# A change to a kernel

A Trainium2 kernel in raw Bass. Each change is traced through the code before it is run; then its result is given, and at the end why.

## The inputs

From the reference program:

~~~python
D_MODEL = 1024
BATCH = 1
SEQ = 512
DEPTH = 1
DEC_BATCH = 8
DEC_SEQ = 4
PAST_LEN = 2048
PAGE_SIZE = 128
HEAD_DIM = 64
HEADS_PER_GROUP = 8
DIL_GROUPS = ((128, 1), (512, 4), (2048, 16))
N_DIL = len(DIL_GROUPS)
N_ATTN_HEADS = N_DIL * HEADS_PER_GROUP
ATTN_WIDTH = N_ATTN_HEADS * HEAD_DIM
ATTN_OUT = HEADS_PER_GROUP * HEAD_DIM
ROT_DIM = HEAD_DIM // 4
ROPE_THETA = 500000.0
QUERY_BLOCK = 128
CONV_WIDTH = D_MODEL
CONV_K = 3
N_EXPERT_GROUPS = 4
EXPERTS_PER_GROUP = 4
TOP_K_IN_GROUP = 2
D_EXPERT = 512
RMS_EPS = 1e-6
IN_COLS = 3 * CONV_WIDTH + 3 * ATTN_WIDTH + 2 * D_MODEL
kernel_name = 'hybrid_conv_dilattn_hmoe_step'
~~~

The reference program's inputs, by name, type and shape:

~~~text
x_prompt: float32 [1, 512, 1024]
x_sample: float32 [8, 4, 1024]
cache_k1: float32 [1, 8, 128, 8, 64]
cache_v1: float32 [1, 8, 128, 8, 64]
cache_k2: float32 [1, 8, 512, 8, 64]
cache_v2: float32 [1, 8, 512, 8, 64]
cache_k3: float32 [1, 8, 2048, 8, 64]
cache_v3: float32 [1, 8, 2048, 8, 64]
state_conv: float32 [1, 8, 2, 1024]
c_prompt: float32 [1, 1024]
c_sample: float32 [8, 1024]
norm1_g: float32 [1, 1024]
norm2_g: float32 [1, 1024]
normf_g: float32 [1024]
w_ada: float32 [1, 1024, 6144]
b_ada: float32 [1, 6144]
w_in: float32 [1, 1024, 9728]
conv_w: float32 [1, 3, 1024]
w_conv_out: float32 [1, 1024, 1024]
w_attn_out: float32 [1, 512, 1024]
w_o: float32 [1, 1024, 1024]
w_rg: float32 [1, 1024, 4]
b_rg: float32 [1, 4]
w_re: float32 [1, 1024, 16]
b_re: float32 [1, 16]
w1: float32 [1, 4, 4, 1024, 512]
w3: float32 [1, 4, 4, 1024, 512]
w2: float32 [1, 4, 4, 512, 1024]
~~~

## The kernel

This version passes the check below. Parts that the changes do not touch are left out, as marked.

~~~python
from contextlib import ExitStack
import concourse.bass as bass
from concourse import mybir
F32 = mybir.dt.float32
F32R = mybir.dt.float32r
BF16 = mybir.dt.bfloat16
U16 = mybir.dt.uint16
I32 = mybir.dt.int32
ALU = mybir.AluOpType
ACT = mybir.ActivationFunctionType
AX = mybir.AxisListType
P = 128
D = 1024
KC = D // P
SEQ = 512
DEC_B, DEC_T = 8, 4
NS = DEC_B * DEC_T
NT = SEQ + NS
HALF = NT // 2
TILES = SEQ // P
# ... lines 21 to 24 left out
WINDOWS = (128, 512, 2048)
# ... lines 26 to 28 left out
NE, DE = 16, 512
FC = DE // P
TS = 96
# ... lines 32 to 35 left out
MAX_PAIRS = (MAX_TILES + 1) // 2
XTILES = 2 * MAX_PAIRS + 1
ZROW = XTILES * TS - 1
GROUPS32 = TG * 2 * MAX_PAIRS
TABLE = 32
# ... lines 41 to 52 left out
RING = 4
# ... lines 54 to 57 left out
ADA_AT = {4 * i + 3: nb for i, nb in enumerate(ADA_MID)}
SLOTS_B = 2 * 9
# ... lines 60 to 62 left out
UNITS = TILES
KEYS_P = SEQ + 2 * P
KEYS_S = 2 * SEQ + P + GROUPS * NS
# ... lines 66 to 71 stand in the diff
           state_conv, c_prompt, c_sample, norm1_g, norm2_g, normf_g, w_ada, b_ada, w_in, conv_w,
           w_conv_out, w_attn_out, w_o, w_rg, b_rg, w_re, b_re, w1, w3, w2,
           k_ident, k_tri, k_small, k_ropec, k_ropes, k_maskp, k_masks,
# ... lines 75 to 81 left out
    y_rows = nc.dram_tensor("y_rows", [XTILES * TS, D], F32, kind="Internal").ap()
    base = -(-nc.sbuf_base // 64) * 64
    top = nc.sbuf_top
    class Region:
        def __init__(self, at):
            self.at = at
        def __call__(self, name, shape, dt=F32):
            n = 2 if dt in (BF16, U16) else 4
            for s in shape[1:]:
                n *= s
            t = nc.alloc_sbuf_tensor_at(name, shape, dt, offset=self.at)
            self.at += -(-n // 32) * 32
            assert self.at <= top, (name, self.at, top)
            return t
    keep = Region(base)
    ident = keep("ident", [P, P])
# ... lines 98 to 102 left out
    prow = Region(keep.at)("prow", [9 * KC, 3, P])
# ... lines 104 to 107 left out
    stat = keep("stat", [P, 8])
    rstd = keep("rstd", [P, 8])
# ... lines 110 to 112 left out
    adar = Region(yb_at)("adar", [P, RING, 2, BLOCK])
    yb = keep("yb", [P, KC, NT])
    hHi = keep("hHi", [P, KC, NT], F32R)
    hraw = Region(keep.at)("hraw", [P, KC, NT])
# ... lines 117 to 124 left out
    r = Region(oT_at)
# ... lines 126 to 128 left out
    r = Region(c_region)
# ... lines 130 to 137 left out
    r = Region(keep.at)
# ... lines 139 to 157 left out
    r = Region(rope_at)
# ... lines 159 to 163 left out
    r = Region(keep.at)
# ... lines 165 to 177 left out
    ltok = Region(pTs_at)("ltok", [2 + 2 * DEC_B, D])
    r = Region(kTs_at)
# ... lines 180 to 185 left out
    zrow = Region(top - 2048 - 64)("zrow", [P, D // 2])
    ybHi = Region(toks_at)("ybHi", [P, KC, NT], F32R)
    ybLo = Region(yb_at)("ybLo", [P, KC, NT], F32R)
    r = Region(c_region)
# ... lines 190 to 198 left out
    r = Region(x2_at)
    x2 = r("x2", [P, TILES + 1, D])
# ... lines 201 to 206 left out
    r = Region(toks_at)
    toks = r("toks", [NS, 3, D])
# ... lines 209 to 218 left out
    sloti = r("sloti", [P, 2, 5], I32)
# ... lines 220 to 222 left out
    tab = r("tab", [1, TABLE + 4], I32)
    r = Region(h2_at)
# ... lines 225 to 234 left out
    upto = Region(r.at)("upto", [P, NE, NE])
    cmpt = r("cmpt", [1, TABLE, NE])
    eidf = r("eidf", [1, TABLE + 16])
    assert r.at <= toks_at
    r = Region(oT_at)
# ... lines 240 to 245 stand in the diff
    hid = r("hid", [P, TG, P])
    hT = r("hT", [P, FC, TS])
    yq = r("yq", [P, 2, TG, DQ])
    gate4 = r("gate4", [P, DQ])
    assert r.at <= oT_at + 3 * KC * DE * 4 + (TILES + 1) * D * 4
    r.at = oT_at + 3 * KC * DE * 4 + (TILES + 1) * D * 4
    e13_1 = r("e13_1", [P, 2, KC, DE])
    h2T_at = r.at
    e2_1 = r("e2_1", [P, FC, D])
    e2_1_end = r.at
    assert r.at <= h2T_at + KC * NT * 4
    r = Region(h2_at)
    xg = r("xg", [P, 2, TG, DQ])
    xg_end = r.at
    yev = Region(tokt_at)("yev", [TS, D])
# ... lines 261 to 264 left out
    r = Region(base + P * 4)
    gwq = Region(r.at)("gwq", [P, TG, DQ])
    gw = r("gw", [TS, D])
    diag = Region(r.at)("diag", [P, 2, P])
    place = r("place", [TS, NT])
    slotq = r("slotq", [P, 2, 5])
    piece = r("piece", [P, 2, TG], I32)
# ... lines 272 to 277 stand in the diff
    assert r.at <= oT_at - 64
    r = Region(h2T_at)
    xaT = r("xaT", [P, KC, NT])
# ... lines 281 to 286 left out
    slotr = r("slotr", [P, 2, 5], I32)
# ... lines 288 to 293 left out
    hd = Region(e2_1_end)("hd", [P, 3, GROUPS32])
    r = Region(xg_end)
    lo4 = r("lo4", [P, 2, 5, P])
    msk = r("msk", [P, 2, 5, GROUPS32])
    wv = r("wv", [P, 2, 5, GROUPS32])
    tv = r("tv", [P, 2, 5, GROUPS32])
# ... lines 300 to 306 stand in the diff
    psum = nc.alloc_psum_tensor("psum", [P, 8, 512], F32)
    BANK_S, BANK_O, BANK_KV, BANK_MISC = 2, 5, 6, 7
    score = [psum[:, BANK_S + 2 * h:BANK_S + 2 * h + 2, :].rearrange("p b n -> p (b n)") for h in range(2)]
    mixed_o = psum[:, BANK_O, 2 * P:3 * P]
    turned = psum[:, 4:8, :].rearrange("p b n -> p (b n)")
    def first_y(g):
# ... lines 313 to 319 stand in the diff
    wao = w_attn_out[0].rearrange("(k p) n -> p k n", p=P)
    wgc = win[:, :, COL_GC:COL_GC + D]
    wga = win[:, :, COL_GA:COL_GA + D]
# ... lines 323 to 325 left out
    w2_v = w2[0].rearrange("g e (p t) f -> (g e) p (t f)", t=FC)
# ... lines 327 to 335 left out
    def half_source(w_v, e, half):
        n = w_v.shape[2] // 2
        return w_v[bass.ds(e, 1)].rearrange("e p f -> (e p) f")[:, n * half:n * half + n]
# ... lines 339 to 349 left out
    def branch_source(j, cols):
        if j == 0:
            return wco[:, :, cols], wraw[:, 0]
        if j == 2:
            return wao[:, :, cols], wraw[:, 2, 0:AC]
        return (wgc if j == 1 else wga)[:, :, cols], wraw[:, j]
# ... lines 356 to 358 left out
    SHIFTS = []
    for g in (2, 1):
# ... lines 361 to 363 left out
        for b in range(DEC_B):
            for kv in range(1 if g == 2 else 2):
                for i in range(parts):
                    src = caches[g][kv][0, b, DEC_T + i * n:DEC_T + (i + 1) * n].rearrange("r h d -> (r h d)")
                    dst = sample_kv[g][kv][0, b, i * n:(i + 1) * n].rearrange("r h d -> (r h d)")
                    SHIFTS.append((dst.rearrange("(x y) -> x y", x=64), src.rearrange("(x y) -> x y", x=64)))
    for kv in range(2):
        src = caches[0][kv][0, :, DEC_T:].rearrange("b r h d -> b (r h d)")
        dst = sample_kv[0][kv][0, :, 0:WINDOWS[0] - DEC_T].rearrange("b r h d -> b (r h d)")
        SHIFTS.append((dst.rearrange("b (x y) -> x b y", x=16), src.rearrange("b (x y) -> x b y", x=16)))
# ... lines 374 to 395 left out
    slot_of = {s: i for i, s in enumerate(dec_slots)}
# ... lines 397 to 412 left out
    def unit_at(G, slot):
        c, r_ = divmod(G - SLOTS_B, SLOTS_B)
# ... lines 415 to 420 left out
    with ExitStack() as ctx:
# ... lines 422 to 440 left out
        sqrt_done = sem("sqrt_done")
# ... lines 442 to 503 left out
        late_in = sem("late_in")
# ... lines 505 to 545 left out
        ye_ev = sem("ye_ev")
        ye_out = [sem("ye_out0"), sem("ye_out1")]
        yg_in = [sem(f"yg_in{k}") for k in range(TILES + 1)]
        f_mix = sem("f_mix")
        f_gate = sem("f_gate")
        y_pe = sem("y_pe")
        piece_done = sem("piece_done")
        f_sq = sem("f_sq")
        f_y = sem("f_y")
# ... lines 555 to 577 left out
        def _(sp):
            sp.dma_start(ident[:, :], k_ident).then_inc(cst_in, 16)
# ... lines 580 to 593 left out
            def cache_units(m):
                for w in range(2 * K_UNITS):
# ... lines 596 to 608 left out
                    dst = kvr[:, w % 2, :, 0:512 * n]
                    if n == 2:
                        dst = dst.rearrange("p b (r n) -> p b r n", r=2)
                    sp.dma_start(dst, cache_source(w)).then_inc(kv_in[w % 2], 16)
# ... lines 613 to 618 left out
            for m in range(RING, C0):
# ... lines 620 to 632 left out
                if m < SHIFTS_AB + RING:
                    dst, src = SHIFTS[m - RING]
                    sp.dma_start(dst, src).then_inc(shift_out, 16)
                if m in ZERO_AT:
# ... lines 637 to 641 left out
                    zdst = y_rows[TS * n0:TS * n1].rearrange("(p r) (o n) -> p (r o) n", p=TS, o=2)
                    zsrc = zrow[0:TS, :].rearrange("p (o n) -> p o n", o=1)
                    sp.dma_start(zdst, zsrc.to_broadcast([TS, 2 * (n1 - n0), D // 2])).then_inc(xz_out, 16)
            for m in range(C0, C0 + RING):
                sp.wait_ge(lo_done, m - RING + 1)
                src, dst = branch_source(m - C0, slice(0, P))
                sp.dma_start(dst, src).then_inc(raw_in[m % RING], 16)
                cache_units(m)
            def shift_v3(b, j):
                n = (WINDOWS[2] - DEC_T) // 4
                src = cache_v3[0, b, DEC_T + j * n:DEC_T + (j + 1) * n].rearrange("b r h d -> (b r h d)")
                dst = v3_s[0, b, j * n:(j + 1) * n].rearrange("b r h d -> (b r h d)")
                sp.dma_start(dst.rearrange("(x y) -> x y", x=64), src.rearrange("(x y) -> x y", x=64))\
                    .then_inc(shift_out, 16)
            with sp.Fori(0, KC - 1) as f:
                for j in range(RING):
                    shift_v3(bass.ds(f, 1), j)
                    sp.wait_ge(lo_done, 4 * f + (C0 + j + 1))
                    src, dst = branch_source(j, bass.ds(f * P + P, P))
                    sp.dma_start(dst, src).then_inc(raw_in[j], 16)
            for m in range(D0, N_P):
                sp.wait_ge(lo_done, m - RING + 1)
                sp.dma_start(wraw[:, m % RING], piece_source(m)).then_inc(raw_in[m % RING], 16)
                if m == D0 + RING - 1:
                    sp.wait_ge(grp, 2 * (D0 - 1))
                    for a in (0, 2):
                        sp.dma_start(x2[:, a:a + 2, :], xall_v[:, a:a + 2, :]).then_inc(xr_in, 16)
                if m == D0 + RING + 1:
# ... lines 670 to 672 left out
                    sp.dma_start(toks[:, :, :], mod_rows[1:9].unsqueeze(1).to_broadcast([DEC_B, DEC_T, 3, D]))\
                        .then_inc(rows_in, 16)
                if m == N_P - 2:
                    sp.wait_ge(grp, 2 * D0)
                    sp.wait_ge(g_lo, 2 * KC)
                    sp.dma_start(x2[0:NS, TILES, :], xs_v).then_inc(xr_in, 16)
                    sp.wait_ge(wr_pad, 1)
                    sp.dma_start(wr[:, :, 0:4], w_rg[0].rearrange("(k p) n -> p k n", p=P)).then_inc(late_in, 16)
                    sp.dma_start(wr[:, :, 4:20], w_re[0].rearrange("(k p) n -> p k n", p=P)).then_inc(late_in, 16)
            sp.dma_start(tri[:, :], k_tri).then_inc(late_in, 16)
            sp.dma_start(cst[:, :], k_small[:, 0:96]).then_inc(late_in, 16)
            sp.dma_start(br[:, 0:4], b_rg.to_broadcast([P, 4])).then_inc(late_in, 16)
            sp.dma_start(br[:, 4:20], b_re.to_broadcast([P, 16])).then_inc(late_in, 16)
# ... lines 686 to 695 left out
            for j in range(RING):
                shift_v3(slice(KC - 1, KC), j)
            sp.wait_ge(grp, 2 * N_P)
            sp.dma_start(iota[:, :], k_small[:, 96:96 + TS]).then_inc(late_in, 16)
# ... lines 700 to 703 left out
            for i, tt in enumerate(PICK_ORDER):
# ... lines 705 to 719 left out
            before_last = sp.value_load(tab[0:1, TABLE + 1:TABLE + 2], min_val=NE // 2 - 1, max_val=MAX_PAIRS - 1)
            with sp.Fori(2, pairs) as jp:
                for q in range(2):
                    next_expert(jp, q, sp.value_load(tab[0:1, bass.ds(2 * jp + q, 1)], min_val=0, max_val=NE - 1))
            sp.dma_start(place[:, :], k_small[0:TS, 96 + TS:96 + TS + NT]).then_inc(late_in, 16)
            sp.wait_ge(ye_ev, 6 * before_last + 6)
            for n in (2, 3):
# ... lines 727 to 736 stand in the diff
                    sp.dma_start(ys_v, x2[0:NS, tt, :]).then_inc(y_out, 16)
            sp.wait_ge(y_out, 16 * (TILES + 1))
            sp.wait_ge(shift_out, 16 * (SHIFTS_AB + 4 * KC))
# ... lines 740 to 742 left out
        def _(pe):
            pe.wait_ge(cst_in, 128)
            pe.transpose(psum[:, 0, 0:88], rows[:, :], ident[0:88, 0:88]).then_inc(first_T, 1)
            pe.wait_ge(silu_done, 1)
            for k in range(KC):
                mm = pe.transpose(psum[:, 1, 16 * k:16 * k + 9], ctok[:, P * k:P * k + P], ident[0:9, 0:9])
            mm.then_inc(first_T, 1)
            for k in range(KC):
                mm = pe.transpose(psum[:, 2, 16 * k:16 * k + 16], sttok[:, P * k:P * k + P], ident[0:16, 0:16])
# ... lines 752 to 758 left out
            def modulation_T(bank):
                pe.transpose(psum[:, bank, 0:P], mrow[:, 0:P], ident[:, :]).then_inc(mT_pe, 1)
            def keep_warm(n):
                for _ in range(n):
                    pe.matmul(psum[:, 2, :], ident[:, :], adarB[:, 0, 0, :], start=True, stop=True)
# ... lines 764 to 780 left out
            for tt in range(TILES + 1):
# ... lines 782 to 786 left out
                for k in range(KC):
                    mm = pe.transpose(psum[:, 2 * (tt % 2) + k // 4, P * (k % 4):P * (k % 4) + n],
                                      xt[0:n, tt, P * k:P * k + P], ident[0:n, 0:n])
# ... lines 790 to 792 left out
            def project(m, slot, xhi, xlo, t, k_n=KC, free=None, fresh=False, mixed=False):
                if free is not None:
                    pe.wait_ge(bank_free[t], free)
                cols = slice(HALF * t, HALF * t + HALF)
                for k in range(k_n):
                    if fresh:
                        pe.wait_ge(hlo_done, k + 1)
                    if mixed:
                        pe.wait_ge(g_lo, 2 * k + t + 1)
                    for n, (w, x) in enumerate(((whi, xhi), (wlo, xhi), (whi, xlo))):
                        mm = pe.matmul(psum[:, t, 0:HALF], w[:, slot, k, :], x[:, k, cols],
                                       start=(k == 0 and n == 0), stop=(k == k_n - 1 and n == 2))
                mm.then_inc(grp, 1)
            def keys_values_T(G):
# ... lines 807 to 826 left out
                pe.transpose(psum[:, BANK_MISC, 0:P], src[:, at:at + P], ident[:, :]).then_inc(kn_pe, 1)
# ... lines 828 to 895 left out
            def probs_T_s(half):
# ... lines 897 to 901 left out
                pe.transpose(turned[0:GROUPS * NS, 9 * P:10 * P], ps_[:, half, NEW_COL:NEW_COL + GROUPS * NS],
                             ident[:, :]).then_inc(spt_pe, 1)
# ... lines 904 to 988 left out
            def mixed_T(f):
# ... lines 990 to 994 left out
                pe.transpose(psum[0:NS, 4, 0:P], op[:, f % 2, SEQ:NT], ident[:, :]).then_inc(opT_pe, 1)
            def rows_shift(f):
                if f == 5:
                    pe.wait_ge(late_in, 96)
# ... lines 999 to 1047 left out
            router(1, 3, 0, slice(0, SEQ)).then_inc(lr_pe, 1)
            pe.wait_ge(xaT_dve, 3)
            router(0, 4, 256, slice(SEQ, NT))
            router(1, 4, 256, slice(SEQ, NT)).then_inc(lr_pe, 1)
# ... lines 1052 to 1061 left out
            for i in range(2):
                for c in range(2):
                    cols = slice(512 * c, 512 * c + 512)
# ... lines 1065 to 1085 left out
            for i, tt in enumerate(PICK_ORDER):
# ... lines 1087 to 1089 left out
                for g in range(TG):
                    for r_ in range(4):
                        mm = pe.matmul(psum[32 * r_:32 * r_ + 32, 5 + g, 0:DQ], first[0:n, tt, 32 * g:32 * g + 32],
                                       h2[0:n, tt, r_, :], start=(i == 0), stop=(i == TILES))
# ... lines 1094 to 1112 left out
            def outer(jp, u, g):
                pe.wait_ge(hT_done, 6 * jp + (3 * u + g + 1))
                if u:
                    pe.wait_ge(ye_ev, 6 * jp + (3 * u + g + 1))
                for fc in range(FC):
                    for n in range(4):
                        mm = pe.matmul((psum[:, 3 + g, 0:DQ] if u else first_y(g))[32 * n:32 * n + 32], hT[:, fc, 32 * g:32 * g + 32],
                                       e2[u % 2][:, fc, DQ * n:DQ * n + DQ], start=(fc == 0), stop=(fc == FC - 1))
# ... lines 1121 to 1135 left out
            def slot_table():
                pe.wait_ge(moved_act, 4)
                pe.wait_ge(slot_done, 4)
                for n, (values, tiles) in enumerate(((wv, range(TILES)), (wv, (TILES,)), (tv, range(TILES + 1)))):
                    parts_ = [(r_, tt) for r_ in range(2) for tt in tiles]
                    for i, (r_, tt) in enumerate(parts_):
                        kk = P if tt < TILES else NS
                        mm = pe.matmul(table[:, GROUPS32 * n:GROUPS32 * n + GROUPS32], lo4[0:kk, r_, tt, :],
                                       values[0:kk, r_, tt, :], start=(i == 0), stop=(i == len(parts_) - 1))
# ... lines 1145 to 1150 left out
            pairs = pe.value_load(tab[0:1, TABLE:TABLE + 1], min_val=NE // 2, max_val=MAX_PAIRS)
            before_last = pe.value_load(tab[0:1, TABLE + 1:TABLE + 2], min_val=NE // 2 - 1, max_val=MAX_PAIRS - 1)
            with pe.Fori(0, before_last) as jp:
# ... lines 1154 to 1159 stand in the diff
                for fc in range(FC):
# ... lines 1161 to 1189 stand in the diff
                act.dma_start(xt[:, a:a + 2, :], xall_v[:, a:a + 2, :]).then_inc(x_in, 16)
            act.dma_start(xt[0:NS, TILES, :], xs_v).then_inc(x_in, 16)
            act.wait_ge(cst_in, 128)
# ... lines 1193 to 1195 left out
            for tt in range(TILES + 1):
# ... lines 1197 to 1199 left out
                act.activation(junk[0:n, :], xt[0:n, tt, :], ACT.Square,
                               accum_out=stat[0:n, tt:tt + 1]).then_inc(sq_done, 1)
            act.wait_ge(ms_done, 1)
            act.activation(rstd[:, :], stat[:, :], ACT.Sqrt).then_inc(sqrt_done, 1)
# ... lines 1204 to 1210 left out
            for tt in range(TILES + 1):
                n = P if tt < TILES else NS
                act.activation(xt[0:n, tt, :], xt[0:n, tt, :], ACT.Copy, scale=rstd[0:n, tt:tt + 1]).then_inc(xn_done, 1)
# ... lines 1214 to 1237 left out
            def decode(i):
# ... lines 1239 to 1248 left out
                if i in EXP_AT:
                    half = EXP_AT[i]
                    act.wait_ge(ss_nb, half + 1)
                    act.activation(ps_[:, half], ps_[:, half], ACT.Exp, bias=sst[:, half, 1:2], scale=SCALE,
                                   accum_out=sst[:, half, 2:3]).then_inc(ss_exp, 1)
            for G in range(2 * C0):
# ... lines 1255 to 1279 left out
                if u:
                    for h in range(2):
                        act.wait_ge(s_nb, 2 * u[0] + h + 1)
                        act.activation(pr[:, h], pr[:, h], ACT.Exp, bias=nb[:, h:h + 1], scale=SCALE,
                                       accum_out=rs[:, h:h + 1]).then_inc(s_exp, 1)
# ... lines 1285 to 1290 left out
                if kind(m) in "qkvu":
                    act.wait_ge(grp, G + 1)
                    if kind(m) in "qk":
# ... lines 1294 to 1296 left out
                        dst = rb[:, t, :]
                    elif kind(m) == "v":
                        if m >= 3:
                            act.wait_ge(kn_pe, 2 * (m // 3))
                        dst = vf[:, HALF * t:HALF * t + HALF]
                    else:
# ... lines 1303 to 1305 left out
                        dst = u_sb[:, t, :]
                    act.activation(dst, psum[:, t, 0:HALF], ACT.Copy).then_inc(bank_free[t], 1)
# ... lines 1308 to 1335 left out
            for f in range(KC):
                if D0 + LEAD + 1 + f < N_P:
                    split_hi_at(D0 + LEAD + 1 + f)
                if f == KC - 1:
                    act.activation(rstd[:, TILES + 1:8], stat[:, TILES + 1:8], ACT.Sqrt).then_inc(sqrt_done, 1)
# ... lines 1341 to 1345 left out
                for tt in range(TILES + 1 if f < KC - 1 else 3):
                    n = P if tt < TILES else NS
                    act.activation(sqj[0:n, tt, :], x2[0:n, tt, P * f:P * f + P], ACT.Square,
                                   accum_out=sqp[0:n, tt, f:f + 1]).then_inc(ss2_done, 1)
# ... lines 1350 to 1352 left out
            act.wait_ge(sqrt_done, 2)
            act.activation(rstd[:, :], stat[:, :], ACT.Sqrt).then_inc(sqrt_done, 1)
# ... lines 1355 to 1359 left out
            for i in range(2):
                act.activation(diag[:, i, :], ident[:, :], ACT.Copy, scale=rstd[:, 2 + i:3 + i]).then_inc(xn_done, 1)
# ... lines 1362 to 1373 left out
            act.sem_inc(ye_ev, 6)
# ... lines 1375 to 1381 left out
            def weigh(jp, q, first=False, shared=False):
                if not first:
                    act.wait_ge(piece_done, 2 * jp + (q + 2))
                    act.wait_ge(ye_ev, 6 * jp + (3 * q + 3))
# ... lines 1386 to 1390 left out
                else:
                    act.wait_ge(ye_ev, 6 * jp + (3 * q + 6))
                for n in range(2 if shared else 4):
                    act.dma_start(y_rows[bass.ds((2 * jp + q) * TS, TS), DQ * n:DQ * n + DQ].rearrange("(g r) d -> r g d", g=TG),
                                  yq[32 * n:32 * n + 32, q]).then_inc(ye_out[q], 16)
            def tile(jp, q, first=False, second=False, shared=False, last=False):
# ... lines 1397 to 1399 left out
                if last:
                    act.wait_ge(piece_done, 2 * jp + 4)
                    act.wait_ge(ye_ev, 6 * jp + (3 * q + 3))
# ... lines 1403 to 1413 left out
            before_last = act.value_load(tab[0:1, TABLE + 1:TABLE + 2], min_val=NE // 2 - 1, max_val=MAX_PAIRS - 1)
            tile(0, 1, second=True)
            with act.Fori(1, before_last) as jp:
                for q in range(2):
                    tile(jp, q)
            tile(before_last, 0, shared=True)
# ... lines 1420 to 1435 stand in the diff
        @block.vector
        def _(dve):
            local = [0]
            def own(ins):
                local[0] += 1
                ins.then_inc(dve_local, 1)
                dve.wait_ge(dve_local, local[0])
            own(dve.memset(stat[:, :], 1.0))
            own(dve.memset(cT[:, :, :], 0.0))
            dve.wait_ge(cst_in, 128)
            own(dve.tensor_reduce(fold[:, :], ident[:, :].rearrange("p (j i) -> p i j", j=RING), AX.X, ALU.add))
# ... lines 1447 to 1470 left out
            def modulate(half):
                ks = slice(4 * half, 4 * half + 4)
# ... lines 1473 to 1481 left out
                dst = hraw[:, ks, SEQ:NT].rearrange("p k (b q) -> p k b q", q=DEC_T)
                shape = [P, 4, DEC_B, DEC_T]
                own(dve.tensor_tensor(dst, src, A1[:, ks, 1:9].unsqueeze(3).to_broadcast(shape), ALU.mult))
                dve.tensor_tensor(dst, dst, modT[:, ks, 1:9].unsqueeze(3).to_broadcast(shape), ALU.add)\
# ... lines 1486 to 1497 left out
            dve.tensor_scalar(stat[:, :], stat[:, :], 1.0 / D, EPS, ALU.mult, ALU.add).then_inc(ms_done, 1)
            dve.wait_ge(sqrt_done, 1)
            dve.reciprocal(rstd[:, :], rstd[:, :]).then_inc(rec_done, 1)
# ... lines 1501 to 1580 left out
            def decode(i):
# ... lines 1582 to 1592 left out
                if w is not None:
                    half, _, g, rp = kv_units[w]
                    n = 256 if g else P + GROUPS * NS
                    cols = slice(P * TILE0[g, rp], P * TILE0[g, rp] + n)
# ... lines 1597 to 1599 left out
                    dve.tensor_tensor_reduce(out=ps_[:, half, cols], in0=psum[:, 2 + w % 2, 0:n],
                                             in1=masks[:, half, cols].bitcast(BF16), scale=1.0, scalar=NEG, op0=ALU.add,
                                             op1=ALU.max, accum_out=smx[:, half, w % 5:w % 5 + 1]).then_inc(ss_mx, 1)
# ... lines 1603 to 1612 left out
                if what == "O":
                    dve.wait_ge(so_pe, x + 1)
                    for hh in range(2):
                        part = slice(HD * hh, HD * hh + HD)
                        src = psum[part, 4, 0:P].rearrange("p (k j n) -> p k j n", k=AC, j=4)[:, :, :, 4 * hh:4 * hh + 4]
                        dst = oT[part, :, SEQ + 16 * x:SEQ + 16 * x + 16].rearrange("p k (j q) -> p k j q", q=DEC_T)
                        dve.tensor_copy(dst, src).then_inc(so_ev, 1)
            SWAP = [i + 8 if i < 8 else i - 8 if i < 16 else i for i in range(32)]
            for G in range(2 * C0):
# ... lines 1622 to 1653 left out
                if u:
# ... lines 1655 to 1661 left out
                    for h in range(2):
                        dve.tensor_tensor_reduce(out=pr[:, h], in0=score[h][:, 0:KEYS_P], in1=maskp[:, a].bitcast(BF16),
                                                 scale=1.0, scalar=NEG, op0=ALU.add, op1=ALU.max,
                                                 accum_out=nmx[:, h:h + 1]).then_inc(s_mx, 1)
# ... lines 1666 to 1694 left out
                elif kind(m) == "c":
                    f = (m - A0) // 3
                    cols = slice(HALF * t, HALF * t + HALF)
# ... lines 1698 to 1706 left out
                elif kind(m) == "b":
                    f = (m - A0) // 3
                    conv(f, 1 + t)
                    for n in range(2) if t == 1 else ():
                        cols = slice(HALF * n, HALF * n + HALF)
                        dve.wait_ge(bank_free[n], m + 1)
                        dve.tensor_tensor(yb[:, f, cols], gb[:, n, :], yv[:, cols], ALU.mult).then_inc(yb_done, 1)
# ... lines 1714 to 1726 left out
            with dve.Fori(0, KC) as f:
                for j in range(RING):
                    split_lo((j + LEAD) % RING, 4 * f + (C0 + j + LEAD + 1))
                    for t in range(2):
# ... lines 1731 to 1733 left out
                        if j == 3:
                            cols = slice(HALF * t, HALF * t + HALF)
# ... lines 1736 to 1747 left out
            def residual(f):
                if f == 0:
                    dve.wait_ge(xr_in, 16 * 3)
                dve.wait_ge(opT_pe, f + 1)
                if f == 0:
                    own(dve.memset(sqp[:, :, :], 1.0))
                cols = slice(P * f, P * f + P)
                dve.tensor_tensor(x2[:, 0:TILES, cols], psum[:, 2 + f % 2, :].rearrange("p (a n) -> p a n", n=P),
                                  x2[:, 0:TILES, cols], ALU.add)
                dve.tensor_tensor(x2[0:NS, TILES, cols], psum[0:NS, 4, 0:P], x2[0:NS, TILES, cols], ALU.add)\
                   .then_inc(x2_done, 1)
            def scaled(f):
                cols = slice(P * f, P * f + P)
# ... lines 1761 to 1767 left out
            for m in range(D0, N_P):
# ... lines 1769 to 1799 left out
                if f == 6:
                    dve.wait_ge(late_in, 96)
# ... lines 1802 to 1819 left out
            dve.tensor_scalar(stat[:, :], stat[:, :], 1.0 / D, EPS, ALU.mult, ALU.add).then_inc(ms_done, 1)
# ... lines 1821 to 1830 left out
            dve.wait_ge(sqrt_done, 3)
            dve.reciprocal(rstd[:, :], rstd[:, :]).then_inc(rec_done, 1)
            dve.wait_ge(rec_done, 2)
            def normed(tt):
                n = P if tt < TILES else NS
                shift = (tokt if tt < TILES else toks)[0:n, 1, :]
                dve.scalar_tensor_tensor(h2[0:n, tt, :, :], quarters(xa[0:n, tt, :]), rstd[0:n, tt:tt + 1],
                                         quarters(shift), ALU.mult, ALU.add).then_inc(h2_done, 1)
# ... lines 1839 to 1882 left out
            dve.wait_ge(late_in, 112)
# ... lines 1884 to 1892 left out
            normed(1)
            normed(TILES)
# ... lines 1895 to 1917 left out
            for r_ in range(2):
                own(dve.tensor_tensor(onehot[:, r_], onehot[:, r_], onehot[:, 3], ALU.mult))
# ... lines 1920 to 1944 left out
            for r_ in range(2):
                own(dve.tensor_tensor(tv[:, r_], msk[:, r_], tokv[:, :].unsqueeze(2).to_broadcast([P, 5, GROUPS32]),
                                      ALU.mult))
            dve.sem_inc(slot_done, 1)
            def tile(jp, q, first=False, second=False, last=False):
                nx = 1 - q
                def next_slots():
                    at = bass.ds(6 * jp + (3 * q + 3), TG)
# ... lines 1953 to 1961 left out
                def last_slots():
                    for g in range(TG):
                        own(dve.tensor_copy(xgl[32 * g:32 * g + 32, :].unsqueeze(2),
                                            hd[32 * g:32 * g + 32, :, bass.ds(6 * jp + (3 * q + g), 1)]))
                    dve.sem_inc(piece_done, 1)
                def weighted(jp, q, first=False):
                    dve.wait_ge(ye_out[q], 64 * jp + 64)
                    for g in range(TG):
                        dve.wait_ge(g_done, 6 * jp + (3 * q + g + 1))
                        dve.wait_ge(ye_pe, 6 * jp + (3 * q + (6 if first else g + 4)))
                        out = dve.tensor_tensor(yq[:, q, g, :], first_y(g) if first else psum[:, 3 + g, 0:DQ], gwq[:, g, :],
                                                ALU.mult)
                        if not first:
# ... lines 1975 to 1981 stand in the diff
                    for g in range(TG):
                        dve.transpose(xs[:, nx, :, 32 * g:32 * g + 32], channels_of(xg[:, nx, g, :]))\
# ... lines 1984 to 1988 left out
                def turned_hidden(g):
                    dve.wait_ge(hid_done, 6 * jp + (3 * q + g + 1))
                    dve.transpose(hT[:, :, 32 * g:32 * g + 32], hid[:, g, :].rearrange("p (i t) -> p t i", t=FC))\
# ... lines 1992 to 2001 left out
                turned_hidden(1)
                gated(2)
# ... lines 2004 to 2025 stand in the diff
                    return
                if second:
# ... lines 2028 to 2039 left out
            for n in range(4):
                part = slice(32 * n, 32 * n + 32)
# ... lines 2042 to 2044 left out
            zs, qs = (t[:, :, :].rearrange("p r t -> p (r t)") for t in (slotz, slotq))
            own(dve.tensor_tensor(qs, slots, ntile[:, 6:7].to_broadcast([P, 10]), ALU.is_ge))
            own(dve.tensor_scalar(zs, slots, -1.0, float(ZROW), ALU.mult, ALU.add))
# ... lines 2048 to 2053 stand in the diff
            with dve.Fori(1, before_last) as jp:
                for q in range(2):
# ... lines 2056 to 2081 stand in the diff
            pool.wait_ge(ada_pe, len(ADA_FIRST))
            pool.memset(QB[:, :, :, :, :], 0.0).then_inc(zrow_done, 1)
            pool.wait_ge(zrow_done, 2)
# ... lines 2085 to 2090 left out
            for G in range(2 * B_P + 8):
                m, t = divmod(G, 2)
                if m < B_P and kind(m) in "qk":
                    R = 4 * (m // 3) + 2 * (m % 3) + t
                    cols = slice(HALF * t, HALF * t + HALF)
# ... lines 2096 to 2100 left out
                    pool.tensor_tensor(t1[:, t, :], rb[:, t, :], ropec[:, cols], ALU.mult).then_inc(rot_done, 1)
                    pool.wait_ge(shuf_done, R + 1)
                    pool.tensor_tensor(shb[:, t, :], shb[:, t, :], ropes[:, cols], ALU.mult)\
                        .then_inc(rot_done, 1)
                    rotated += 2
                if t == 0 and 1 <= m and m - 1 < B_P and kind(m - 1) in "qk":
# ... lines 2107 to 2109 left out
                    if kv == 0:
                        pool.wait_ge(rot_done, rotated)
                        for h in range(2):
                            part = slice(HD * h, HD * h + HD)
# ... lines 2114 to 2138 left out
            for g in range(GROUPS):
                for kv, src in enumerate((kn_rows, vn_rows)):
                    dst = sample_kv[g][kv][0, :, WINDOWS[g] - DEC_T:].rearrange("b q h d -> b (q h d)")
                    pool.dma_start(dst, src[g].rearrange("(b q) n -> b (q n)", q=DEC_T)).then_inc(state_out, 16)
# ... lines 2143 to 2146 left out
            def rows_of(q):
                for g in range(TG):
                    pool.indirect_dma_start(xg[:, q, g, :], None, x_pieces,
                                            bass.IndirectOffsetOnAxis(piece[:, q, g:g + 1], 0)).then_inc(xg_in[q], 16)
# ... lines 2151 to 2158 left out
            before_last = pool.value_load(tab[0:1, TABLE + 1:TABLE + 2], min_val=NE // 2 - 1, max_val=MAX_PAIRS - 1)
# ... lines 2160 to 2163 left out
            with pool.Fori(1, before_last) as jp:
                for q in range(2):
                    next_rows(jp, q)
            next_rows(before_last, 0)
# ... lines 2168 to 2188 stand in the diff
def _kv(b, rows):
    return (1, b, rows, HEADS, HD)
_OUTS = [(1, SEQ, D), (DEC_B, DEC_T, D)] \
# ... lines 2192 to 2228 left out
        own = (new // DEC_T)[None, :] == 4 * half + j[:, None]
# ... lines 2230 to 2251 left out
def kernel(**inputs):
# ... lines 2253 to 2262 left out
    for i, shape in enumerate(_OUTS):
# ... lines 2264 to 2267 left out
~~~

## The check

Each version is built for the chip and then run in the instruction-level simulator with its race detector on. The run must end, and the outputs must be finite and agree with the reference within bounds. A version can fail by a data race, a semaphore race, a deadlock, NaN or inf, wrong values, a read of memory that it has not written, or a refusal by the build. The simulator fills memory that was never written with NaN and refuses most reads of bytes that still belong to an earlier tile. The race detector takes semaphore waits and drains, with what follows from them, as order. Queue order serves between TensorE's matmuls and transposes, except in the row-tile case below; on another engine it does not order a compute instruction's write after an earlier compute instruction's read, whatever the distance. It also counts as data races, when nothing orders them, two engines on one PSUM bank and 32-partition quadrant, reads included; two matmuls from different row tiles of one tiling mode into one bank and quadrant; and two Pool instructions in which different Q7 cores both read or both write the same 16 partitions, the cores being counted from each operand's start partition. A wait on an engine's compute instruction covers its earlier compute instructions. Most reads of SBUF or PSUM bytes last written under another tensor's name are refused, padding included.

## Change 1, to the kernel above

~~~diff
--- before.py
+++ after.py
@@ -66,6 +66,7 @@
 ROT = 8
 LAST_ORDER = (TILES, 0, 1, 2, 3)
 NORM_ORDER = (1, 2, 0, 3, 4)
+PLACE_BANK = (0, 2, 6, 4, 0)
 XA_AT = {3: (0,), 4: (1,), 5: (2, 3), 6: (4, 5), 7: (6,)}
 XA_BANK = (7, 5, 6, 0, 1, 7, 5, 6)
 def _build(nc, x_prompt, x_sample, cache_k1, cache_v1, cache_k2, cache_v2, cache_k3, cache_v3,
@@ -240,6 +241,7 @@
     e13_0 = r("e13_0", [P, 2, KC, DE])
     e2_0 = r("e2_0", [P, FC, D])
     xa = Region(r.at)("xa", [P, TILES + 1, D])
+    yc = Region(r.at - FC * D * 4)("yc", [P, 2, 2, D])
     early4 = Region(r.at + 2 * D * 4)("early4", [P, (TILES + 1) * TG, 4, 32], BF16)
     xs = r("xs", [P, 2, KC, TS])
     sil = r("sil", [P, TG, P])
@@ -272,6 +274,8 @@
     xgl = r("xgl", [TS, 3])
     slotz = r("slotz", [P, 2, 5])
     slotg = r("slotg", [P, 2, 5], I32)
+    slots2 = r("slots2", [2 * NS, 1], I32)
+    both = r("both", [2 * NS, NS])
     ntile = r("ntile", [P, 8])
     fq = r("fq", [P, 2, 2, TG])
     lohi = r("lohi", [P, TG])
@@ -300,7 +304,7 @@
     assert r.at <= onehot_at
     r = Region(oT_at)
     ya = r("ya", [P, 2, 2, D])
-    accs = r("accs", [NS, 2, D])
+    accs = r("accs", [2 * NS, 2, D])
     junk3 = r("junk3", [P, D])
     normf = r("normf", [P, D])
     assert r.at <= oT_at + 2 * size
@@ -313,7 +317,7 @@
         return psum[:, 6 + g // 2, DQ * (g % 2):DQ * (g % 2) + DQ]
     table = psum[:, 7, DQ:DQ + 3 * GROUPS32]
     def summed(i):
-        return psum[:, 2 * (i % 4):2 * (i % 4) + 2, :].rearrange("p b n -> p (b n)")
+        return psum[:, PLACE_BANK[i]:PLACE_BANK[i] + 2, :].rearrange("p b n -> p (b n)")
     win = w_in[0].rearrange("(k p) n -> p k n", p=P)
     wada = w_ada[0].rearrange("(k p) n -> p k n", p=P)
     wco = w_conv_out[0].rearrange("(k p) n -> p k n", p=P)
@@ -727,10 +731,9 @@
                 sp.dma_start(y_rows[bass.ds(2 * before_last * TS, TS), DQ * n:DQ * n + DQ].rearrange("(g r) d -> r g d", g=TG),
                              yq[32 * n:32 * n + 32, 0]).then_inc(ye_out[0], 16)
             sp.wait_ge(a_pe, 8 * pairs)
-            sp.wait_ge(late_in, 128)
             sp.dma_start(normf[:, :], normf_g.rearrange("(a n) -> a n", a=1).to_broadcast([P, D])).then_inc(late_in, 16)
             for i, tt in enumerate(LAST_ORDER[k] for k in NORM_ORDER):
-                sp.wait_ge(f_y, i + 1)
+                sp.wait_ge(*((f_gate, 4) if tt == TILES else (f_y, i + 1 if i < 2 else i)))
                 if tt < TILES:
                     sp.dma_start(yall_v[:, tt, :], x2[:, tt, :]).then_inc(y_out, 16)
                 else:
@@ -1154,6 +1157,17 @@
                 for u in (1, 2):
                     outers(jp, u)
                     inners(jp, u + 1)
+            def placing(i, c, start=True, stop=True):
+                tt = LAST_ORDER[i]
+                n = P if tt < TILES else NS
+                return pe.matmul(psum[0:n, PLACE_BANK[i] + c, :], place[:, P * tt:P * tt + n],
+                                 yev[:, 512 * c:512 * c + 512], start=start, stop=stop)
+            def residual(i, c, start):
+                return pe.matmul(psum[:, PLACE_BANK[i] + c, :], ident[:, :],
+                                 x2[:, LAST_ORDER[i], 512 * c:512 * c + 512], start=start, stop=not start)
+            pe.wait_ge(ye_ev, 6 * before_last + 6)
+            for c in range(2):
+                residual(3, c, True)
             pe.wait_ge(e2_in[1], 32 * before_last + 32)
             pe.wait_ge(hT_done, 6 * before_last + 6)
             for n in range(2):
@@ -1161,29 +1175,27 @@
                     mm = pe.matmul(psum[0:TS, 6 + n, :], hT[:, fc, :],
                                    e2[1][:, fc, 512 * n:512 * n + 512], start=(fc == 0), stop=(fc == FC - 1))
                 mm.then_inc(ye_pe, 1)
-            def placing(i, c):
-                tt = LAST_ORDER[i]
-                n = P if tt < TILES else NS
-                cols = slice(512 * c, 512 * c + 512)
-                mm = pe.matmul(psum[0:n, 2 * (i % 4) + c, :], place[:, P * tt:P * tt + n], yev[:, cols], start=True,
-                               stop=(i < 3))
-                if i >= 3:
-                    mm = pe.matmul(psum[:, 2 * (i % 4) + c, :], ident[:, :], x2[:, tt, cols], start=False, stop=True)
-                return mm
             pe.wait_ge(slot_done, 5)
             pe.wait_ge(ye_ev, 6 * pairs + 1)
-            placing(0, 0)
+            placing(0, 0, stop=False)
             placing(1, 0)
+            placing(2, 0)
+            placing(3, 0, start=False)
             pe.wait_ge(ye_ev, 6 * pairs + 2)
-            placing(0, 1).then_inc(y_pe, 1)
+            placing(0, 1, stop=False)
+            pe.wait_ge(yg_in[TILES], 16)
+            for c in range(2):
+                mm = pe.matmul(psum[0:NS, PLACE_BANK[0] + c, :], both[:, :], accs[:, 0, 512 * c:512 * c + 512], start=False,
+                               stop=True)
+            mm.then_inc(y_pe, 1)
             placing(1, 1).then_inc(y_pe, 1)
-            for i in (2, 3, 4):
-                if i == 4:
-                    pe.wait_ge(f_gate, 1)
-                if i >= 3:
-                    pe.wait_ge(yg_in[LAST_ORDER[i]], 32)
-                placing(i, 0)
-                placing(i, 1).then_inc(y_pe, 1)
+            placing(2, 1).then_inc(y_pe, 1)
+            placing(3, 1, start=False).then_inc(y_pe, 1)
+            pe.wait_ge(f_gate, 1)
+            for c in range(2):
+                placing(4, c, stop=False)
+                mm = residual(4, c, False)
+            mm.then_inc(y_pe, 1)
         @block.scalar
         def _(act):
             for a in (0, 2):
@@ -1420,16 +1432,12 @@
             tile(before_last, 1, last=True)
             act.wait_ge(sqrt_done, 3)
             act.activation(rstd[:, TILES + 1:8], stat[:, TILES + 1:8], ACT.Sqrt).then_inc(sqrt_done, 1)
-            for i, a in enumerate(LAST_ORDER):
+            for i, a in enumerate(LAST_ORDER[k] for k in NORM_ORDER):
                 n = P if a < TILES else NS
-                if i < 3:
-                    act.wait_ge(f_mix, i + 1)
-                else:
-                    act.wait_ge(y_pe, i + 1)
+                act.wait_ge(*((f_gate, 2) if a == TILES else (f_mix, i + 1 if i < 2 else i)))
                 if i:
                     act.wait_ge(f_sq, i)
-                act.activation(junk3[0:n, :], x2[0:n, a, :] if i < 3 else summed(i), ACT.Square,
-                               accum_out=stat[0:n, a:a + 1]).then_inc(f_sq, 1)
+                act.activation(junk3[0:n, :], x2[0:n, a, :], ACT.Square, accum_out=stat[0:n, a:a + 1]).then_inc(f_sq, 1)
                 act.wait_ge(f_sq, i + 1)
                 act.activation(rstd[0:n, a:a + 1], stat[0:n, a:a + 1], ACT.Sqrt, bias=ntile[0:n, 5:6], scale=1.0 / D)\
                    .then_inc(sqrt_done, 1)
@@ -1975,7 +1983,7 @@
                             out.then_inc(ye_ev, 1)
                 def placed():
                     own(dve.tensor_scalar(xgl[:, 2:3], xgl[:, 2:3], -4.25, 0.25, ALU.add, ALU.mult))
-                    dve.wait_ge(late_in, 128)
+                    dve.wait_ge(late_in, 144)
                     dve.tensor_scalar(place[:, :], place[:, :], xgl[:, 2:3], None, ALU.is_equal).then_inc(slot_done, 1)
                 def next_rows():
                     dve.wait_ge(xg_in[nx], 48 * jp + 48)
@@ -2004,22 +2012,14 @@
                 turned_hidden(2)
                 if last:
                     placed()
-                    dve.wait_ge(yg_in[0], 32)
-                    for r_ in range(2):
-                        own(dve.tensor_tensor(x2[:, 0, :], x2[:, 0, :], ya[:, 0, r_], ALU.add))
-                    dve.wait_ge(yg_in[TILES], 32)
-                    own(dve.tensor_tensor(accs[:, 0], accs[:, 0], accs[:, 1], ALU.add))
                     dve.wait_ge(g_done, 6 * jp + (3 * q + 1))
                     for n in range(2):
                         cols = slice(512 * n, 512 * n + 512)
                         dve.wait_ge(ye_pe, 6 * jp + (3 * q + n + 4))
                         dve.tensor_tensor(yev[:, cols], psum[0:TS, 6 + n, :], gw[:, cols], ALU.mult).then_inc(ye_ev, 1)
-                        if n == 0:
-                            own(dve.tensor_tensor(accs[:, 0], accs[:, 0], toks[:, 2, :], ALU.mult))
-                            own(dve.tensor_tensor(x2[0:NS, TILES, :], x2[0:NS, TILES, :], accs[:, 0], ALU.add))
-                    dve.wait_ge(yg_in[1], 32)
-                    for r_ in range(2):
-                        own(dve.tensor_tensor(x2[:, 1, :], x2[:, 1, :], ya[:, 1, r_], ALU.add))
+                        dve.wait_ge(yg_in[n], 32)
+                        for r_ in range(2):
+                            own(dve.tensor_tensor(x2[:, n, :], x2[:, n, :], ya[:, n, r_], ALU.add))
                     return
                 next_rows()
                 if first:
@@ -2048,6 +2048,9 @@
             own(dve.tensor_tensor(zs, zs, qs, ALU.mult))
             own(dve.tensor_tensor(zs, zs, slots, ALU.add))
             own(dve.memset(ntile[:, 5:6], EPS))
+            for r_ in range(2):
+                own(dve.tensor_copy(slots2[NS * r_:NS * r_ + NS, :], slotz[0:NS, r_, TILES:TILES + 1]))
+            own(dve.tensor_tensor(both[:, :], ident[0:2 * NS, 0:NS], ident[0:2 * NS, NS:2 * NS], ALU.add))
             dve.tensor_copy(slotg[:, :, :], slotz[:, :, :]).then_inc(tab_done, 1)
             before_last = dve.value_load(tab[0:1, TABLE + 1:TABLE + 2], min_val=NE // 2 - 1, max_val=MAX_PAIRS - 1)
             tile(0, 1, second=True)
@@ -2056,26 +2059,36 @@
                     tile(jp, q)
             tile(before_last, 0)
             tile(before_last, 1, last=True)
-            dve.wait_ge(late_in, 144)
-            for i, tt in enumerate(LAST_ORDER[:3]):
-                n = P if tt < TILES else NS
+            def chosen_sum(n):
+                dve.wait_ge(yg_in[2 + n], 32)
+                own(dve.tensor_tensor(yc[:, n, 0], yc[:, n, 0], yc[:, n, 1], ALU.add))
+            def mixed(i, out, share):
                 dve.wait_ge(y_pe, i + 1)
-                dve.wait_ge(yg_in[tt], 32)
-                share = summed(i)[0:n]
-                if i == 0:
-                    dve.tensor_tensor(accs[:, 1], share, toks[:, 2, :], ALU.mult).then_inc(f_gate, 1)
-                    dve.wait_ge(f_gate, 1)
-                    share = accs[:, 1]
-                dve.tensor_tensor(x2[0:n, tt, :], x2[0:n, tt, :], share, ALU.add).then_inc(f_mix, 1)
-            for i in NORM_ORDER:
+                dve.tensor_tensor(out, summed(i), share, ALU.add).then_inc(f_mix, 1)
+            def root(i):
                 tt = LAST_ORDER[i]
                 n = P if tt < TILES else NS
-                if i < 3:
-                    dve.wait_ge(f_mix, i + 1)
-                dve.wait_ge(sqrt_done, i + 5)
-                own(dve.reciprocal(rstd[0:n, tt:tt + 1], rstd[0:n, tt:tt + 1]))
-                dve.scalar_tensor_tensor(x2[0:n, tt, :], x2[0:n, tt, :] if i < 3 else summed(i), rstd[0:n, tt:tt + 1],
-                                         normf[0:n, :], ALU.mult, ALU.mult).then_inc(f_y, 1)
+                dve.wait_ge(sqrt_done, NORM_ORDER.index(i) + 5)
+                return dve.reciprocal(rstd[0:n, tt:tt + 1], rstd[0:n, tt:tt + 1])
+            def normed(i):
+                tt = LAST_ORDER[i]
+                own(root(i))
+                dve.wait_ge(f_mix, i)
+                dve.scalar_tensor_tensor(x2[:, tt, :], x2[:, tt, :], rstd[:, tt:tt + 1], normf[:, :], ALU.mult, ALU.mult)\
+                   .then_inc(f_y, 1)
+            dve.wait_ge(y_pe, 1)
+            dve.tensor_tensor(accs[0:NS, 1], summed(0)[0:NS], toks[:, 2, :], ALU.mult).then_inc(f_gate, 1)
+            mixed(1, x2[:, 0, :], x2[:, 0, :])
+            chosen_sum(0)
+            mixed(2, x2[:, 1, :], x2[:, 1, :])
+            mixed(3, x2[:, 2, :], yc[:, 0, 0])
+            chosen_sum(1)
+            normed(1)
+            root(0).then_inc(f_gate, 1)
+            mixed(4, x2[:, 3, :], yc[:, 1, 0])
+            normed(2)
+            normed(3)
+            normed(4)
         @block.gpsimd
         def _(pool):
             pool.memset(zrow[:, :], 0.0).then_inc(zrow_done, 1)
@@ -2168,21 +2181,21 @@
             pool.wait_ge(ye_out[0], 64 * pairs + 64)
             pool.wait_ge(ye_out[1], 64 * pairs)
             pool.sem_inc(zrow_done, 1)
-            def fetch(dst, r_, tt, op):
-                at = bass.IndirectOffsetOnAxis(slotg[0:P if tt < TILES else NS, r_, tt:tt + 1], 0)
-                if op == ALU.add and r_ == 1:
-                    pool.wait_ge(yg_in[tt], 16)
-                pool.indirect_dma_start(dst, None, y_rows, at, compute_op=op).then_inc(yg_in[tt], 16)
+            def fetch(dst, at, tt):
+                pool.indirect_dma_start(dst, None, y_rows, bass.IndirectOffsetOnAxis(at, 0)).then_inc(yg_in[tt], 16)
             for r_ in range(2):
-                fetch(ya[:, 0, r_], r_, 0, ALU.bypass)
+                fetch(ya[:, 0, r_], slotg[:, r_, 0:1], 0)
+            fetch(accs[:, 0], slots2[:, :], TILES)
             for r_ in range(2):
-                fetch(accs[:, r_], r_, TILES, ALU.bypass)
-            for tt in range(2, TILES):
-                fetch(x2[:, tt], 0, tt, ALU.add)
-            for r_ in range(2):
-                fetch(ya[:, 1, r_], r_, 1, ALU.bypass)
-            for tt in range(2, TILES):
-                fetch(x2[:, tt], 1, tt, ALU.add)
+                fetch(ya[:, 1, r_], slotg[:, r_, 1:2], 1)
+            for n in range(2):
+                for r_ in range(2):
+                    fetch(yc[:, n, r_], slotg[:, r_, 2 + n:3 + n], 2 + n)
+            pool.wait_ge(f_gate, 1)
+            pool.tensor_tensor(x2[0:NS, TILES, :], x2[0:NS, TILES, :], accs[0:NS, 1], ALU.add).then_inc(f_gate, 1)
+            pool.wait_ge(f_gate, 3)
+            pool.scalar_tensor_tensor(x2[0:NS, TILES, :], x2[0:NS, TILES, :], rstd[0:NS, TILES:TILES + 1], normf[0:NS, :],
+                                      ALU.mult, ALU.mult).then_inc(f_gate, 1)
 _INS = ['x_prompt', 'x_sample', 'cache_k1', 'cache_v1', 'cache_k2', 'cache_v2', 'cache_k3', 'cache_v3', 'state_conv',
         'c_prompt', 'c_sample', 'norm1_g', 'norm2_g', 'normf_g', 'w_ada', 'b_ada', 'w_in', 'conv_w', 'w_conv_out',
         'w_attn_out', 'w_o', 'w_rg', 'b_rg', 'w_re', 'b_re', 'w1', 'w3', 'w2']
~~~

### Trace

1. Hunks, in order.
- `PLACE_BANK = (0, 2, 6, 4, 0)` is new, and `summed(i)` uses it.
- `yc` [P,2,2,D] is laid at `r.at - FC * D * 4`, over `e2_0`.
- `slots2` and `both` are added to the low region. `accs` grows to 64 partitions.
- SP drops `wait_ge(late_in, 128)` and waits `f_gate` 4 or `f_y` per tile.
- PE seeds banks 4 and 5 with `x2` tile 2, places tiles in new banks, and adds the sample rows by `both` times `accs`.
- ACT squares only `x2`, in the order 0, 1, TILES, 2, 3.
- DVE waits `late_in` 144 in `placed`, folds `ya` in between the `yev` halves, and has a new tail.
- Pool gathers plainly into `ya`, `accs` and `yc`, then finishes the sample tile.

2. Space. `yc` is 2*2*1024*4 = 16384 bytes, and `FC * D * 4` is 4*1024*4 = 16384, so it covers `e2_0` exactly and ends where `xa` starts. `ya` 16384 + `accs` 8192 + `junk3` 4096 + `normf` 4096 bytes is unchanged, since more partitions cost nothing. `slots2` and `both` add 32 + 128 = 160 bytes, and `assert r.at <= oT_at - 64` guards them. That region's limit `oT_at` cannot be formed, because the `keep` sizes are left out.

3. Is `e2_0` still read when Pool gathers into `yc`? Its last readers are `outers(bl-1, 2)`, the tile (bl,0). Pool first waits `ye_out[0]` at `64 * pairs + 64`. That includes SP's two stores behind `ye_ev` 6*bl+6, and those DVE products wait on `ye_pe`. The reads are over before the gather. The same chain covers partitions 32..63 of `accs` over `e13_0`.

4. Index and selector. `slots2` rows 0..31 copy `slotz[0:NS, 0, TILES]` and rows 32..63 copy the second choice. This is one input per copy, so the two-input quadrant hazard is absent. `both[p, n]` is 1 at p = n and p = n + 32, so the matmul with K=64, M=32 sums both choices. Both are written before the `tab_done` increment on DVE. Pool's wait on it is in left-out lines, and it guarded `slotg`, which is written last. PE reaches `both` after later DVE increments of `ye_ev`.

5. `late_in`: 96, then iota 112, place 128, normf 144. With SP's wait gone the two last DMAs may overlap, and a wait at 128 would be unsafe. Does one remain? `placed` now says `dve.wait_ge(late_in, 144)`, the full total, and the printed tail drops its own wait. Could that deadlock? normf needs `a_pe` 8*pairs, from `inners` issued before the last outer work, and SP's `ye_ev` 6*bl+6 comes from the tile before the last. Neither needs `placed`.

6. Early seed. PE waits `ye_ev` 6*bl+6 and then `residual(3, c, True)` writes banks 4 and 5 with start. The earlier users are the outers in `psum[:, 3 + g]`, read by DVE `weighted`. Tile T completes at count 3T+6, so tile 2*bl completes at 6*bl+6: the last read of banks 3..5 is done. Does DVE need later PE work to reach that count? Those products wait on the earlier `ye_pe`, on `g_done` and on `ye_out`, none of which needs later PE work, so there is no cycle. `x2[:, 2, :]` has no gather adding to it now, and DVE next writes it in `mixed(3)` after `y_pe` 4.

7. Remaining banks. `placing(2, 0)` writes bank 6 after `ye_ev` 6*pairs+1, when DVE has read bank 6. `placing(2, 1)` writes bank 7 only after 6*pairs+2. Bank 0 is opened by `placing(0,0,stop=False)`, with other groups in banks 2, 6 and 4, so no start clears another group's bits. Then `both` adds to banks 0 and 1 on partitions 0..31, the quadrant placed before. Both operand sets start at partition 0, K=96 then K=64, hence no second row position, and queue order serves. `placing(4, ...)` reuses banks 0 and 1 after `f_gate` 1, the increment on DVE's read of `summed(0)`.

8. The last DVE tile. For n=0 `yev` takes cols 0..511, then `yg_in[0]` 32 and two owned adds. For n=1 it takes cols 512..1023, then `yg_in[1]`. The gathers need only the earlier stores, so they finish whatever PE does next. PE reads the first `yev` half while DVE writes the other, on disjoint bytes.

9. `y_pe` increments are i=0:1, i=1:2, i=2:3, i=3:4, i=4:5, and DVE waits i+1. `mixed(3)` adds `yc[:,0,0]`, summed under `yg_in[2]` 32, to a PSUM value already holding x2. `mixed(4)` does so with `yc[:,1,0]`. `mixed(1)` and `mixed(2)` add the x2 that already holds `ya`. Every term appears once. For the sample rows, (placed + chosen) times `toks[:, 2, :]` lands in `accs[0:NS, 1]` and Pool adds x2.

10. `f_mix` counts 1..4 for tiles 0, 1, 2, 3. ACT waits 1, 2, `f_gate` 2, 3, 4. `sqrt_done` stands at 4 before the loop, so tile 0 gives 5, tile 1 gives 6, TILES 7, then 8 and 9. DVE waits `NORM_ORDER.index(i) + 5`: 5, 6, 7 for root(0), 8, 9. `f_y` reaches 1, 2, 3, 4, and SP waits 1, 2, `f_gate` 4, 3, 4.

11. Can two increments meet one `f_gate` wait? DVE makes 1. Pool waits 1 and makes 2. ACT waits 2. root(0) makes 3 only after `sqrt_done` 7, which ACT gives after its wait on 2. Pool waits 3 and makes 4. The chain is strict. It also covers Pool's overwrite of `x2[0:NS, TILES]`: ACT's Square is finished (`f_sq` 3 precedes the square root), the reciprocal carries the third increment, and normf was waited for by DVE in `placed`.

12. Deadlock in the tail: DVE stops at root(0) until ACT has done TILES, which needs Pool's add, which needs the first `f_gate` and the issue of the gathers. ACT's wait for `f_mix` 3 comes after TILES, and that count comes before root(0) anyway. PE's fifth group needs `f_gate` 1 only. No loop appears.

13. Operands. Pool's tensor_tensor and scalar_tensor_tensor touch SBUF only, on partitions 0..31, so its PSUM ban is kept and each core stays on its own partitions. The Trainium skill does not say in "GPSIMD Engine Reference" whether the scalar form is offered there, a small doubt. DVE's `mixed` has one PSUM input. The later `normed` redefinition follows every use of the former.

14. Weighing: no fault was met. The riskiest new access is PE's early seeding of banks 4 and 5, closed by `pe.wait_ge(ye_ev, 6 * before_last + 6)`. The next is Pool's final write, closed by `pool.wait_ge(f_gate, 3)`. What remains is the unseen region limit and the Pool instruction form. The forecast is a pass.

Verdict before the run: it passes the check (chance of passing: 84 in 100).

### Result

The version was refused by the build.

~~~text
ValueError: I-11326: Engine Pool is invalid for TensorScalarPtr instruction. Must be DVE. A scalar_tensor_tensor runs only on the Vector engine (DVE), and the compiler refuses the program. Use nc.vector.scalar_tensor_tensor
  line 2278, in kernel: _build(nc, *args)
  line 2092, in _build: @block.gpsimd
  line 2197, in _: pool.scalar_tensor_tensor(x2[0:NS, TILES, :], x2[0:NS, TILES, :], rstd[0:NS, TILES:TILES + 1], normf[0:NS, :],
~~~

## Trying a fix

The build says that `Pool` is an invalid engine for `TensorScalarPtr`, the instruction behind `scalar_tensor_tensor`, and names line 2197 of the kernel. That line is the last Pool instruction of change 1, which normalises the sample tile `x2[0:NS, TILES, :]` by `rstd[0:NS, TILES:TILES + 1]` and `normf`. Step 13 only doubted this form and forecast a pass. No other printed Pool line uses it. A repair that keeps the step on Pool has to form the same two products with an instruction Pool accepts. `pool.tensor_tensor` already stands in the rope code, and a `[P, 1]` column is broadcast as in `ntile[:, 6:7].to_broadcast([P, 10])`. Two such multiplies need a wait between them, so `f_gate` gains a fifth count and SP's store must wait for 5. Moving the work to DVE would drop the change's division of the tail.

~~~diff
--- before.py
+++ after.py
@@ -734,5 +734,5 @@
             sp.dma_start(normf[:, :], normf_g.rearrange("(a n) -> a n", a=1).to_broadcast([P, D])).then_inc(late_in, 16)
             for i, tt in enumerate(LAST_ORDER[k] for k in NORM_ORDER):
-                sp.wait_ge(*((f_gate, 4) if tt == TILES else (f_y, i + 1 if i < 2 else i)))
+                sp.wait_ge(*((f_gate, 5) if tt == TILES else (f_y, i + 1 if i < 2 else i)))
                 if tt < TILES:
                     sp.dma_start(yall_v[:, tt, :], x2[:, tt, :]).then_inc(y_out, 16)
@@ -2195,6 +2195,8 @@
             pool.tensor_tensor(x2[0:NS, TILES, :], x2[0:NS, TILES, :], accs[0:NS, 1], ALU.add).then_inc(f_gate, 1)
             pool.wait_ge(f_gate, 3)
-            pool.scalar_tensor_tensor(x2[0:NS, TILES, :], x2[0:NS, TILES, :], rstd[0:NS, TILES:TILES + 1], normf[0:NS, :],
-                                      ALU.mult, ALU.mult).then_inc(f_gate, 1)
+            pool.tensor_tensor(x2[0:NS, TILES, :], x2[0:NS, TILES, :], rstd[0:NS, TILES:TILES + 1].to_broadcast([NS, D]),
+                               ALU.mult).then_inc(f_gate, 1)
+            pool.wait_ge(f_gate, 4)
+            pool.tensor_tensor(x2[0:NS, TILES, :], x2[0:NS, TILES, :], normf[0:NS, :], ALU.mult).then_inc(f_gate, 1)
 _INS = ['x_prompt', 'x_sample', 'cache_k1', 'cache_v1', 'cache_k2', 'cache_v2', 'cache_k3', 'cache_v3', 'state_conv',
         'c_prompt', 'c_sample', 'norm1_g', 'norm2_g', 'normf_g', 'w_ada', 'b_ada', 'w_in', 'conv_w', 'w_conv_out',
~~~

Both multiplies are plain `tensor_tensor` on SBUF, all operands starting at partition 0, and the order of the products is unchanged. Counts 1 to 3 of `f_gate` keep their meaning; 4 orders the second multiply after the first, and 5 releases the store. No space is added. The risks are a refusal of the broadcast operand on Pool and a second fault that the build refusal hid. Both look small. Chance of passing: 85 in 100.

The patched version passed the check.

The run confirms that Pool takes `tensor_tensor` with `rstd` broadcast along the row, and that the counts 4 and 5 of `f_gate` hold; the patched version was not run on a chip. The patch cures the fault and keeps the sample tile's last step on Pool. It gives up only the single instruction. One wording in the try is false: "Step 13 only doubted this form and forecast a pass". The forecast stands in step 14.

## Why change 1 failed

The deciding rule is the message's own: the instruction form belongs to the Vector engine alone. Operands, partitions and semaphore values play no part. Before the change this multiplication stood in the DVE block, where the form is allowed. The change moved the sample tile's share to Pool and kept the form.

On a chip. The build refuses this version, so no program exists and nothing reaches a chip.

The trace in hindsight. Step 13 reached the right line and did not settle it. It checked that the operands lie in SBUF on partitions 0..31, called the scalar form "a small doubt", and step 14 still forecast a pass. Legality for an engine is a separate question from memory and partitions.

The printed code gave a hint, not a proof. Before the change, the printed compute instructions of the Pool block are `memset` and `tensor_tensor`, while the printed uses of `scalar_tensor_tensor` are all on `dve`. The change makes the first printed Pool use, and that should have weighed far more than it did.

Steps 10 and 11 hold: `sqrt_done` gives 5 to 9, `f_mix` 1 to 4, `f_y` 1 to 4 and `f_gate` 1 to 4 in the failing version. The patched version keeps the early seed of banks 4 and 5 that step 14 ranked riskiest, and it passed.

To carry over. When a change moves a DVE computation to Pool, check each instruction form for that engine apart from its operands; `scalar_tensor_tensor` is refused on Pool, while two `tensor_tensor` multiplies, one with the [P, 1] scalar broadcast along the row, build there.
